# A change to a kernel

A Trainium2 kernel in Tile. Each change is traced through the code before it is run; then its result is given, and at the end why.

## The inputs

From the reference program:

~~~python
D_MODEL = 1024
BATCH = 1
SEQ = 512
DEPTH = 1
D_MIX = D_MODEL
D_HGRN = D_MIX // 2
N_HGRN_HEADS = 4
HGRN_HEAD_DIM = D_HGRN // N_HGRN_HEADS
D_CONV = D_MIX - D_HGRN
N_CONV_GROUPS = 8
CONV_WIDTH = 31
D_FF = 2816
CHUNK = 64
ALPHA = (2.0 * DEPTH) ** 0.25
BETA = (8.0 * DEPTH) ** -0.25
LN_EPS = 1e-5
RMS_EPS = 1e-6
D_IN = 4 * D_HGRN + 2 * D_CONV
kernel_name = 'hgrn2_conformer_conv_hybrid_deepnorm'
_first_inputs = setup_inputs
_narrow_inputs = setup_inputs
~~~

The reference program's inputs, by name, type and shape:

~~~text
x: float32 [1, 512, 1024]
ffn1_w_gate: float32 [1, 1024, 2816]
ffn1_w_up: float32 [1, 1024, 2816]
ffn1_w_down: float32 [1, 2816, 1024]
ln1_g: float32 [1, 1024]
ln1_b: float32 [1, 1024]
w_in: float32 [1, 1024, 3072]
lb_logits: float32 [2, 512]
hgrn_norm_g: float32 [1, 512]
conv_w: float32 [1, 31, 1, 512]
conv_b: float32 [1, 512]
conv_ln_g: float32 [1, 512]
conv_ln_b: float32 [1, 512]
w_out: float32 [1, 1024, 1024]
ln2_g: float32 [1, 1024]
ln2_b: float32 [1, 1024]
ffn2_w_gate: float32 [1, 1024, 2816]
ffn2_w_up: float32 [1, 1024, 2816]
ffn2_w_down: float32 [1, 2816, 1024]
ln3_g: float32 [1, 1024]
ln3_b: float32 [1, 1024]
~~~

## The kernel

This version passes the check below.

~~~python
from collections import deque
from itertools import chain
import concourse.bass as bass
import concourse.tile as tile
from concourse import mybir
from concourse._compat import with_exitstack
from concourse.masks import make_identity
F32 = mybir.dt.float32
F32R = mybir.dt.float32r
U8 = mybir.dt.uint8
AF = mybir.ActivationFunctionType
ALU = mybir.AluOpType
PSUM = bass.MemoryType.PSUM
P = 128
T = 512
D = 1024
FF = 2816
NT = T // P
NK = D // P
NF = FF // P
NH = 4
NC = 4
CW = 31
ALPHA = 2.0 ** 0.25
LN_EPS = 1e-5
RMS_EPS = 1e-6
MASKED = (1, 2, 4, 8)
COPIED = (16, 32, 64)
V_LB, V_CB, V_CG, V_CBB, V_CW = 0, 8, 12, 16, 20
V_N = V_CW + NC * CW
AHEAD = 4
PE = mybir.EngineType.PE
MM3, IDLE, IDLE_NORM = 0.65, 1.9, 2.0
@with_exitstack
def decoder_layer(ctx, tc, x_tok, x_t, vec, bcast, ng, w_gu1, w_d1, w_i, w_g, w_col, w_o, w_gu2, w_d2, out):
    nc = tc.nc
    const = ctx.enter_context(tc.tile_pool(name="const", bufs=1))
    act = ctx.enter_context(tc.tile_pool(name="act", bufs=1))
    parts = ctx.enter_context(tc.tile_pool(name="parts", bufs=6))
    raws = ctx.enter_context(tc.tile_pool(name="raws", bufs=2))
    small = ctx.enter_context(tc.tile_pool(name="small", bufs=4))
    banks = ctx.enter_context(tc.tile_pool(name="banks", bufs=1, space=PSUM))
    def bank(i, *shape):
        return banks.tile([P, *(shape or (512,))], F32, tag=f"bank{i}", name=f"bank{i}")
    def fetch(src, shape, pieces, lo_engine):
        raw = raws.tile([P, 1024], F32, tag="raw", name="raw")
        hi = parts.tile([P, 1024], F32R, tag="whi", name="whi")
        lo = parts.tile([P, 1024], F32R, tag="wlo", name="wlo")
        n = 1024 // pieces
        for s in (slice(i * n, (i + 1) * n) for i in range(pieces)):
            nc.sync.dma_start(out=raw[:, s], in_=src[:, s])
        for s in (slice(i * n, (i + 1) * n) for i in range(pieces)):
            nc.scalar.copy(hi[:, s], raw[:, s])
            lo_engine.tensor_tensor(lo[:, s], raw[:, s], hi[:, s].bitcast(F32), op=ALU.subtract)
        a, b = shape
        return hi.rearrange("p (a b) -> p a b", a=a), lo.rearrange("p (a b) -> p a b", a=a)
    todo, ready = deque(), deque()
    def ahead(n):
        while todo and len(ready) < n:
            ready.append(fetch(*todo.popleft()))
    def plan(srcs, shape, lo_engine, pieces=1):
        todo.extend((s, shape, pieces, lo_engine) for s in srcs)
    def unit():
        ahead(1 + AHEAD)
        return ready.popleft()
    tok, ch = (2, 512), (NK, P)
    plan([w_gu1[f, s] for f in range(2) for s in range(2)], ch, nc.vector, 4)
    plan([w_gu1[f, s] for f in range(2, NF) for s in range(2)], ch, nc.vector)
    plan([w_d1[h, u] for h in range(2) for u in range(NF // 2)], tok, nc.vector)
    plan([w_col[n] for n in (8, 9, 10, 11)], ch, nc.vector)
    plan([w_col[n] for n in (0, 4, 1, 5, 12, 13, 14, 15)], ch, nc.gpsimd)
    plan([w_i[u] for u in range(4)], tok, nc.gpsimd)
    plan([w_col[n] for n in (2, 6, 3, 7)], ch, nc.gpsimd)
    plan([w_g[u] for u in range(4)], tok, nc.gpsimd)
    plan([w_o[h, u] for h in range(2) for u in (2, 3, 0, 1)], tok, nc.gpsimd)
    plan([w_gu2[f, s] for f in range(NF) for s in range(2)], ch, nc.vector)
    plan([w_d2[h, u] for h in range(2) for u in range(NF // 2)], tok, nc.vector)
    def mm3(ps, lh, ll, rh, rl, first, last):
        nc.tensor.matmul(ps, lhsT=lh, rhs=rh, start=first, stop=False)
        nc.tensor.matmul(ps, lhsT=lh, rhs=rl, start=False, stop=False)
        nc.tensor.matmul(ps, lhsT=ll, rhs=rh, start=False, stop=last)
    xh = act.tile([P, NK, T], F32R, name="xh")
    xl = act.tile([P, NK, T], F32R, name="xl")
    xres = [act.tile([P, D], F32, name=f"xres{i}") for i in range(NT)]
    ident = const.tile([P, P], F32, name="ident")
    negh = const.tile([P, 1], F32, name="negh")
    vecs = const.tile([P, V_N], F32, name="vecs")
    lb = const.tile([P, NH], F32, name="lb")
    oml = const.tile([P, NH], F32, name="oml")
    masks = const.tile([P, len(MASKED) + 1, P], U8, name="masks")
    gain = const.tile([P, D], F32, name="gain")
    bias = const.tile([P, D], F32, name="bias")
    def load_gb(i):
        nc.sync.dma_start(out=gain, in_=bcast[2 * i:2 * i + 1, :].broadcast_to([P, D]))
        nc.sync.dma_start(out=bias, in_=bcast[2 * i + 1:2 * i + 2, :].broadcast_to([P, D]))
    def rstd_of(var, eps, n):
        r = small.tile([P, n], F32, tag=f"rstd{n}", name="rstd")
        nc.gpsimd.tensor_scalar(r, var, eps, None, op0=ALU.add)
        nc.gpsimd.tensor_tensor(r, r, negh.broadcast_to([P, n]) if n > 1 else negh, op=ALU.pow)
        return r
    def transposed(i, b):
        for half in range(2):
            ps = bank(b + half, 4, P)
            for j in range(4):
                k = 4 * half + j
                nc.tensor.transpose(ps[:, j, :], xres[i][:, k * P:(k + 1) * P], ident)
            h = xh[:, 4 * half:4 * half + 4, i * P:(i + 1) * P]
            l = xl[:, 4 * half:4 * half + 4, i * P:(i + 1) * P]
            nc.scalar.copy(h, ps)
            nc.vector.tensor_tensor(l, ps, h.bitcast(F32), op=ALU.subtract)
    def scaled(i):
        nc.gpsimd.tensor_scalar(xres[i], xres[i], ALPHA, 1.0, op0=ALU.mult, op1=ALU.mult)
    def rows_out(ks, per, lhs, accs, factor, late, finish):
        n_units = len(ks) // per
        stats = [small.tile([P, 2, 6], F32, tag="stats", name="stats") for _ in range(NT)]
        for half in range(2):
            acc = [bank(b) for b in accs[half]]
            n_late = late if half else 0
            def part(u, hi, lo, i):
                for j in range(per):
                    n = per * u + j
                    h, l = lhs(ks[n])
                    mm3(acc[i], h[:, i * P:(i + 1) * P], l[:, i * P:(i + 1) * P],
                        hi[:, j, :], lo[:, j, :], n == 0, n == len(ks) - 1)
            for u in range(n_units - n_late):
                hi, lo = unit()
                for i in range(NT):
                    part(u, hi, lo, i)
            if n_late:
                ahead(n_late)
                kept = [(u, *unit_now()) for u in range(n_units - n_late, n_units)]
                ahead(6 - n_late)
            for i in range(NT):
                if n_late:
                    for u, hi, lo in kept:
                        part(u, hi, lo, i)
                    if i == NT - 1:
                        ahead(6)
                z = xres[i][:, half * 512:(half + 1) * 512]
                nc.vector.scalar_tensor_tensor(z, acc[i], factor, z, op0=ALU.mult, op1=ALU.add)
                nc.vector.bn_stats(stats[i][:, half, :], z)
                if half == 1:
                    mv = small.tile([P, 2], F32, tag="mv", name="mv")
                    nc.vector.bn_aggr(mv, stats[i])
                    r = rstd_of(mv[:, 1:2], LN_EPS, 1)
                    for c in range(2):
                        s = slice(c * 512, (c + 1) * 512)
                        nc.vector.scalar_tensor_tensor(xres[i][:, s], xres[i][:, s], mv[:, 0:1], gain[:, s],
                                                       op0=ALU.subtract, op1=ALU.mult)
                    for c in range(2):
                        s = slice(c * 512, (c + 1) * 512)
                        nc.vector.scalar_tensor_tensor(xres[i][:, s], xres[i][:, s], r, bias[:, s],
                                                       op0=ALU.mult, op1=ALU.add)
                    finish(i)
    def unit_now():
        return ready.popleft()
    def columns(ps, hi, lo, sl=slice(0, T)):
        for k in range(NK):
            mm3(ps[:, sl], hi[:, k, :], lo[:, k, :], xh[:, k, sl], xl[:, k, sl], k == 0, k == NK - 1)
    def four_halved(pp):
        ahead(4)
        us = [unit_now() for _ in range(4)]
        for t in range(2):
            for ps, (hi, lo) in zip(pp, us):
                columns(ps, hi, lo, slice(256 * t, 256 * (t + 1)))
        ahead(AHEAD)
    def ffn(finish, interleaved, halved, late):
        with tc.tile_pool(name="ffn", bufs=1) as fp, tc.tile_pool(name="ffn2", bufs=2) as fp2:
            hh = fp.tile([P, NF, T], F32R, name="hh")
            hl = fp.tile([P, NF, T], F32R, name="hl")
            def evacuate(f, pg, pu):
                s = fp2.tile([P, T], F32, tag="s", name="s")
                nc.scalar.activation(s, pg, AF.Silu)
                nc.vector.tensor_tensor(s, pu, s, op=ALU.mult)
                nc.scalar.copy(hh[:, f, :], s)
                nc.vector.tensor_tensor(hl[:, f, :], s, hh[:, f, :].bitcast(F32), op=ALU.subtract)
            start = 0
            if interleaved:
                us = [unit() for _ in range(4)]
                pp = [bank(i) for i in range(4)]
                for k in range(NK):
                    for ps, (hi, lo) in zip(pp, us):
                        mm3(ps, hi[:, k, :], lo[:, k, :], xh[:, k, :], xl[:, k, :], k == 0, k == NK - 1)
                evacuate(0, *pp[:2])
                evacuate(1, *pp[2:])
                start = 2
            elif halved:
                pp = [bank(i) for i in range(4)]
                four_halved(pp)
                evacuate(0, *pp[:2])
                evacuate(1, *pp[2:])
                start = 2
            for f in range(start, NF):
                pp = []
                for s in range(2):
                    hi, lo = unit()
                    ps = bank(2 * (f % 2) + s)
                    columns(ps, hi, lo)
                    pp.append(ps)
                evacuate(f, *pp)
            rows_out(range(NF), 2, lambda k: (hh[:, k, :], hl[:, k, :]),
                     ((4, 5, 6, 7), (0, 1, 2, 3)), 0.5, late, finish)
    with tc.tile_pool(name="first", bufs=4) as fst:
        for k in range(NK):
            r = fst.tile([P, T], F32, tag="xr", name="xr")
            nc.scalar.dma_start(out=r, in_=x_t[:, k, :])
            nc.scalar.copy(xh[:, k, :], r)
            nc.vector.tensor_tensor(xl[:, k, :], r, xh[:, k, :].bitcast(F32), op=ALU.subtract)
            if k == 0:
                ahead(2)
            elif k == 1:
                ahead(4)
        make_identity(nc, ident)
        nc.gpsimd.memset(negh, -0.5)
        nc.gpsimd.dma_start(out=vecs, in_=vec)
        for i in range(NT):
            nc.gpsimd.dma_start(out=xres[i], in_=x_tok[i])
            scaled(i)
        l0, l1 = vecs[:, V_LB:V_LB + NH], vecs[:, V_LB + NH:V_LB + 2 * NH]
        mx = fst.tile([P, NH], F32, name="mx")
        e = fst.tile([P, 2, NH], F32, name="e")
        nc.vector.tensor_tensor(mx, l0, l1, op=ALU.max)
        nc.vector.tensor_tensor(e[:, 0, :], l0, mx, op=ALU.subtract)
        nc.vector.tensor_tensor(e[:, 1, :], l1, mx, op=ALU.subtract)
        nc.scalar.activation(e, e, AF.Exp)
        nc.vector.tensor_tensor(mx, e[:, 0, :], e[:, 1, :], op=ALU.add)
        nc.vector.reciprocal(mx, mx)
        nc.vector.tensor_tensor(lb, e[:, 0, :], mx, op=ALU.mult)
        nc.vector.tensor_scalar(oml, lb, -1.0, 1.0, op0=ALU.mult, op1=ALU.add)
        ones = fst.tile([P, P], F32, name="ones")
        nc.gpsimd.memset(ones, 1.0)
        mf = fst.tile([P, P], F32, name="mf")
        for n, m in enumerate(MASKED):
            nb = P // (2 * m)
            pat = mf.rearrange("p (b h m) -> p b h m", b=nb, h=2)
            nc.gpsimd.affine_select(out=pat, in_=ones.rearrange("p (b h m) -> p b h m", b=nb, h=2),
                                    pattern=[[-2 * m, nb], [0, 2], [0, m]], compare_op=ALU.is_ge,
                                    fill=0.0, base=0, channel_multiplier=1)
            nc.gpsimd.affine_select(out=pat, in_=pat,
                                    pattern=[[2 * m, nb], [0, 2], [0, m]], compare_op=ALU.is_ge,
                                    fill=0.0, base=m - 1, channel_multiplier=-1)
            nc.gpsimd.affine_select(out=pat, in_=pat,
                                    pattern=[[0, nb], [1, 2], [0, m]], compare_op=ALU.is_gt,
                                    fill=0.0, base=0, channel_multiplier=0)
            nc.gpsimd.tensor_copy(masks[:, n, :], mf)
        nc.gpsimd.tensor_copy(masks[:, len(MASKED), :], ident)
    load_gb(0)
    def after(i):
        transposed(i, 4)
        scaled(i)
    ffn(after, True, False, 4)
    with tc.tile_pool(name="mix", bufs=1) as mp, tc.tile_pool(name="mix2", bufs=2) as mp2:
        load_gb(1)
        fq = mp.tile([P, NH, T], F32, name="fq")
        qk = [mp.tile([P, 2, 2, T], F32, name=f"qk{i}") for i in range(2)]
        v = mp.tile([P, NT, 512], F32, name="v")
        gs = mp.tile([P, NT, 512], F32, name="gs")
        c = mp.tile([P, NC, T], F32, name="c")
        ngb = mp.tile([P, 512], F32, name="ngb")
        diag = [mp.tile([P, NT, P], F32, name=f"diag{i}") for i in range(2)]
        off = [mp.tile([P, 768], F32, name=f"off{i}") for i in range(2)]
        ot = mp.tile([P, NT, NH, P], F32, name="ot")
        ss = mp.tile([P, NT, NH], F32, name="ss")
        nc.gpsimd.dma_start(out=ngb, in_=ng.broadcast_to([P, 512]))
        for d in diag:
            nc.gpsimd.memset(d, 0.0)
        at = {(0, 1): 0, (0, 2): 1, (0, 3): 2, (1, 2): 3, (1, 3): 4, (2, 3): 5}
        turn = [0]
        def next_bank():
            turn[0] ^= 1
            return bank(6 + turn[0])
        def rows(evac):
            ahead(4)
            us = [unit_now() for _ in range(4)]
            for i in range(NT):
                ps = next_bank()
                for u, (hi, lo) in enumerate(us):
                    for j in range(2):
                        k = 2 * u + j
                        mm3(ps, xh[:, k, i * P:(i + 1) * P], xl[:, k, i * P:(i + 1) * P],
                            hi[:, j, :], lo[:, j, :], k == 0, k == NK - 1)
                        yield MM3
                if i == NT - 1:
                    ahead(AHEAD)
                evac(i, ps)
        def cols(evac):
            hi, lo = unit()
            ps = next_bank()
            for k in range(NK):
                mm3(ps, hi[:, k, :], lo[:, k, :], xh[:, k, :], xl[:, k, :], k == 0, k == NK - 1)
                yield MM3
            evac(ps)
        def run(steps):
            for _ in steps:
                pass
        def weave(main, fill):
            owed = 0.0
            for idle in main:
                owed += idle
                while owed > 0.0:
                    t = next(fill, None)
                    if t is None:
                        owed = 0.0
                        break
                    owed -= t
        def value(i, ps):
            nc.scalar.copy(v[:, i, :], ps)
        def gate(i, ps):
            nc.scalar.activation(gs[:, i, :], ps, AF.Sigmoid)
            nc.gpsimd.tensor_tensor(gs[:, i, :], gs[:, i, :], ngb, op=ALU.mult)
        def forget_query(h):
            def forget(ps):
                s = mp2.tile([P, T], F32, tag="t", name="sg")
                nc.scalar.activation(s, ps, AF.Sigmoid)
                f = fq[:, h, :]
                nc.vector.tensor_scalar(f, s, oml[:, h:h + 1], lb[:, h:h + 1], op0=ALU.mult, op1=ALU.add)
                nc.vector.tensor_scalar(qk[h // 2][:, 1, h % 2, :], f, -1.0, 1.0, op0=ALU.mult, op1=ALU.add)
            def query(ps):
                nc.scalar.copy(qk[h // 2][:, 0, h % 2, :], ps)
            return chain(cols(forget), cols(query))
        us = {}
        def gate_of(n, pg):
            s = mp2.tile([P, T], F32, tag="t", name="sg")
            nc.scalar.activation(s, pg, AF.Sigmoid)
            us[n] = mp.tile([P, T + CW - 1], F32, tag=f"u{n}", name="u")
            nc.gpsimd.memset(us[n][:, 0:CW - 1], 0.0)
            return s
        def value_of(n, s, pv):
            nc.vector.tensor_tensor(us[n][:, CW - 1:], pv, s, op=ALU.mult)
        def gated(n):
            got = []
            yield from cols(lambda ps: got.append(gate_of(n, ps)))
            yield from cols(lambda ps: value_of(n, got[0], ps))
        def convolve(ns):
            accs = {n: bank(2 + n % 2) for n in ns}
            for n in ns:
                nc.vector.tensor_scalar(accs[n], us[n][:, 0:T], vecs[:, V_CW + n * CW:V_CW + n * CW + 1],
                                        vecs[:, V_CB + n:V_CB + n + 1], op0=ALU.mult, op1=ALU.add)
            for j in range(1, CW):
                for n in ns:
                    w = V_CW + n * CW + j
                    nc.vector.scalar_tensor_tensor(accs[n], us[n][:, j:j + T], vecs[:, w:w + 1], accs[n],
                                                   op0=ALU.mult, op1=ALU.add)
            for n in ns:
                nc.scalar.copy(c[:, n, :], accs[n])
        nbank = {0: (4, 0), 1: (5, 1)}
        def scores(hp):
            x = qk[hp]
            xf = x.rearrange("p a h t -> p (a h t)")
            q, k = x[:, 0], x[:, 1]
            def score(n, h):
                ps = bank(nbank[h][n % 2], NT, P)
                for g in range(NT):
                    sl = slice(g * P, (g + 1) * P)
                    nc.tensor.matmul(ps[:, g, :], lhsT=k[:, h, sl], rhs=q[:, h, sl], start=True, stop=True)
                return ps
            both = [score(0, h) for h in range(2)]
            f = fq[:, 2 * hp:2 * hp + 2, :]
            nc.vector.tensor_tensor(q, q, f, op=ALU.mult)
            for h in range(2):
                nc.vector.copy_predicated(diag[h], masks[:, len(MASKED):, :].broadcast_to([P, NT, P]), both[h])
            yield IDLE
            tot = f.rearrange("p h t -> p (h t)")
            for n, m in enumerate(MASKED + COPIED + (128, 256)):
                if m <= 64:
                    both = [score(n + 1, h) for h in range(2)]
                else:
                    both = [bank(nbank[h][(n + 1) % 2], NT, P) for h in range(2)]
                for h, ps in enumerate(both):
                    if m == 128:
                        for g in (0, 2):
                            nc.tensor.matmul(ps[:, g, :], lhsT=k[:, h, g * P:(g + 1) * P],
                                             rhs=q[:, h, (g + 1) * P:(g + 2) * P], start=True, stop=True)
                    elif m == 256:
                        for g in (0, 1):
                            nc.tensor.matmul(ps[:, 2 * g:2 * g + 2, :], lhsT=k[:, h, g * P:(g + 1) * P],
                                             rhs=q[:, h, 256:512], start=True, stop=True)
                if m < 256:
                    nb = 2 * T // (2 * m)
                    ov = bass.AP(tensor=xf.tensor, offset=xf.offset + m,
                                 ap=[list(xf.ap[0]), [2 * T - m, 2], [2 * m, nb], [1, m]])
                    tv = bass.AP(tensor=tot.tensor, offset=tot.offset,
                                 ap=[list(tot.ap[0]), [1, 2], [2, nb], [0, m]])
                    nc.vector.tensor_tensor(ov, ov, tv, op=ALU.mult)
                if m < 128:
                    tt = tot.rearrange("p (b two) -> p b two", two=2)
                    t2 = mp2.tile([P, 512], F32, tag="tot", name="tot")[:, 0:nb]
                    nc.vector.tensor_tensor(t2, tt[:, :, 0], tt[:, :, 1], op=ALU.mult)
                    tot = t2
                for h, ps in enumerate(both):
                    if m in MASKED:
                        nc.vector.copy_predicated(diag[h], masks[:, n:n + 1, :].broadcast_to([P, NT, P]), ps)
                    elif m <= 64:
                        for b in range(0, P, 2 * m):
                            nc.scalar.copy(diag[h][b:b + m, :, b + m:b + 2 * m], ps[b:b + m, :, b + m:b + 2 * m])
                    elif m == 128:
                        nc.scalar.copy(off[h][:, 0:P], ps[:, 0, :])
                        nc.scalar.copy(off[h][:, 5 * P:6 * P], ps[:, 2, :])
                    else:
                        nc.scalar.copy(off[h][:, P:5 * P], ps.rearrange("p a b -> p (a b)"))
                yield IDLE
        def values(hp):
            for h in range(2):
                ps = bank(nbank[h][0], NT, P)
                for i in range(NT):
                    for j in range(i + 1):
                        s = diag[h][:, i, :] if i == j else off[h][:, at[j, i] * P:(at[j, i] + 1) * P]
                        nc.tensor.matmul(ps[:, i, :], lhsT=s, rhs=v[:, j, (2 * hp + h) * P:(2 * hp + h + 1) * P],
                                         start=(j == 0), stop=(j == i))
                nc.scalar.copy(ot[:, :, 2 * hp + h, :], ps)
                for i in range(NT):
                    sq = mp2.tile([P, P], F32, tag="sq", name="sq")
                    nc.scalar.activation(sq, ps[:, i, :], AF.Square, accum_out=ss[:, i, 2 * hp + h:2 * hp + h + 1])
        def norm_gate(hp, b):
            hs = slice(2 * hp, 2 * hp + 2)
            ms = small.tile([P, NT, 2], F32, tag="ms", name="ms")
            nc.vector.tensor_scalar(ms, ss[:, :, hs], 1.0 / P, None, op0=ALU.mult)
            r = rstd_of(ms.rearrange("p a b -> p (a b)"), RMS_EPS, 2 * NT)
            for h in range(2):
                n = 2 * hp + h
                for i in range(NT):
                    nc.vector.scalar_tensor_tensor(ot[:, i, n, :], ot[:, i, n, :], r[:, 2 * i + h:2 * i + h + 1],
                                                   gs[:, i, n * P:(n + 1) * P], op0=ALU.mult, op1=ALU.mult)
                ps = bank(b[h], NT, P)
                for i in range(NT):
                    nc.tensor.transpose(ps[:, i, :], ot[:, i, n, :], ident)
                flat = ps.rearrange("p a b -> p (a b)")
                nc.scalar.copy(ah[:, n, :], flat)
                nc.vector.tensor_tensor(al[n], flat, ah[:, n, :].bitcast(F32), op=ALU.subtract)
        def conv_norm():
            for i in range(NT):
                ps = bank(2, 4, P)
                for n in range(NC):
                    nc.tensor.transpose(ps[:, n, :], c[:, n, i * P:(i + 1) * P], ident)
                yield IDLE_NORM
                stt = small.tile([P, 6], F32, tag="cst", name="cst")
                nc.vector.bn_stats(stt, ps.rearrange("p a b -> p (a b)"))
                mv = small.tile([P, 2], F32, tag="mv", name="mv")
                nc.vector.bn_aggr(mv, stt)
                r = rstd_of(mv[:, 1:2], LN_EPS, 1)
                cn = mp2.tile([P, 4, P], F32, tag="t", name="cn")
                nc.vector.tensor_scalar(cn, ps, mv[:, 0:1], r, op0=ALU.subtract, op1=ALU.mult)
                p2 = bank(3, 4, P)
                for n in range(NC):
                    nc.tensor.transpose(p2[:, n, :], cn[:, n, :], ident)
                nc.scalar.copy(c[:, :, i * P:(i + 1) * P], p2)
            for n in range(NC):
                nc.scalar.activation(c[:, n, :], c[:, n, :], AF.Silu, bias=vecs[:, V_CBB + n:V_CBB + n + 1],
                                     scale=vecs[:, V_CG + n:V_CG + n + 1])
                nc.scalar.copy(bh[:, n, :], c[:, n, :])
                nc.vector.tensor_tensor(bl[:, n, :], c[:, n, :], bh[:, n, :].bitcast(F32), op=ALU.subtract)
        first = [bank(i) for i in (6, 7, 0, 1)]
        four_halved(first)
        for n in (0, 1):
            value_of(n, gate_of(n, first[2 * n]), first[2 * n + 1])
        run(forget_query(0))
        run(forget_query(1))
        with tc.manual_schedule(engines={PE}):
            fill = chain(gated(2), gated(3), rows(value))
            weave(scores(0), fill)
            run(fill)
            values(0)
            run(forget_query(2))
            run(forget_query(3))
            fill = rows(gate)
            weave(scores(1), fill)
            convolve((0, 1))
            convolve((2, 3))
            values(1)
            ah = mp.tile([P, NH, T], F32R, tag="qk0", name="ah")
            al = [mp.tile([P, T + CW - 1], F32R, tag=f"u{h}", name=f"al{h}")[:, 0:T] for h in range(NH)]
            bh = mp.tile([P, NC, T], F32R, tag="fq", name="bh")
            bl = mp.tile([P, NC, T], F32R, tag="qk1", name="bl")
            weave(conv_norm(), fill)
            run(fill)
            norm_gate(0, (0, 1))
            norm_gate(1, (4, 5))
        def after_mix(i):
            transposed(i, 6)
            scaled(i)
        rows_out((4, 5, 6, 7, 0, 1, 2, 3), 2,
                 lambda k: (ah[:, k, :], al[k]) if k < NH else (bh[:, k - NH, :], bl[:, k - NH, :]),
                 ((2, 3, 6, 7), (0, 1, 4, 5)), 1.0, 4, after_mix)
    load_gb(2)
    def store(i):
        for c in range(2):
            s = slice(c * 512, (c + 1) * 512)
            nc.sync.dma_start(out=out[i * P:(i + 1) * P, s], in_=xres[i][:, s])
    ffn(store, False, True, 4)
def kernel(**inputs):
    import numpy as np
    import concourse.bacc as bacc
    from concourse.bass_utils import run_bass_kernel_spmd
    a = {n: np.asarray(v) for n, v in inputs.items()}
    def gate_up(g, u):
        w = np.stack([g[0], u[0]]).reshape(2, NK, P, NF, P)
        return w.transpose(3, 0, 2, 1, 4).reshape(NF, 2, P, NK * P)
    def down(w, n):
        return w.reshape(n, 2, P, 2, 512).transpose(3, 0, 2, 1, 4).reshape(2, n, P, 1024)
    def rows(w):
        return w.reshape(4, 2, P, 512).transpose(0, 2, 1, 3).reshape(4, P, 1024)
    x = a["x"][0]
    w_in = a["w_in"][0]
    wq, wf, wi, wg, wv, wc = (w_in[:, 512 * i:512 * (i + 1)] for i in range(6))
    both = np.stack([wc.reshape(D, NC, P), wv.reshape(D, NC, P)], 2).reshape(D, D)
    col = np.concatenate([wf, wq, both], 1).reshape(NK, P, 16, P).transpose(2, 1, 0, 3).reshape(16, P, NK * P)
    per = lambda v: v.reshape(-1, P).T
    vec = np.concatenate(
        [per(a["lb_logits"].reshape(-1)), per(a["conv_b"]), per(a["conv_ln_g"]), per(a["conv_ln_b"]),
         a["conv_w"].reshape(CW, NC, P).transpose(2, 1, 0).reshape(P, NC * CW)], 1)
    arrays = {
        "x_tok": x.reshape(NT, P, D),
        "x_t": x.reshape(T, NK, P).transpose(2, 1, 0),
        "vec": vec,
        "bcast": np.concatenate([a[n] for n in ("ln1_g", "ln1_b", "ln2_g", "ln2_b", "ln3_g", "ln3_b")], 0),
        "ng": a["hgrn_norm_g"].reshape(1, 512),
        "w_gu1": gate_up(a["ffn1_w_gate"], a["ffn1_w_up"]),
        "w_d1": down(a["ffn1_w_down"][0], NF // 2),
        "w_i": rows(wi),
        "w_g": rows(wg),
        "w_col": col,
        "w_o": down(a["w_out"][0], NC),
        "w_gu2": gate_up(a["ffn2_w_gate"], a["ffn2_w_up"]),
        "w_d2": down(a["ffn2_w_down"][0], NF // 2),
    }
    arrays = {n: np.ascontiguousarray(v) for n, v in arrays.items()}
    nc = bacc.Bacc("TRN2", target_bir_lowering=False, num_devices=1)
    args = [nc.dram_tensor(n, v.shape, mybir.dt.from_np(v.dtype), kind="ExternalInput").ap() for n, v in arrays.items()]
    res = nc.dram_tensor("out", (T, D), F32, kind="ExternalOutput").ap()
    with tile.TileContext(nc) as tc:
        decoder_layer(tc, *args, res)
    r = run_bass_kernel_spmd(nc, [arrays], core_ids=[0])
    return r.results[0]["out"].reshape(1, T, D)
~~~

## The check

Each version is built for the chip and then run in the instruction-level simulator with its race detector on. The run must end, and the outputs must be finite and agree with the reference within bounds. A version can fail by a data race, a semaphore race, a deadlock, NaN or inf, wrong values, a read of memory that it has not written, or a refusal by the build. The simulator fills memory that was never written with NaN and refuses most reads of bytes that still belong to an earlier tile. Tile gives a tile its slot at its first write; tiles of one tag take their slots in the order in which the code first writes them, while other ready work may be reordered; a deadlock over slots is found when the kernel is built. The race detector takes semaphore waits and drains, with what follows from them, as order. Queue order serves between TensorE's matmuls and transposes, except in the row-tile case below; on another engine it does not order a compute instruction's write after an earlier compute instruction's read, whatever the distance. It also counts as data races, when nothing orders them, two engines on one PSUM bank and 32-partition quadrant, reads included; two matmuls from different row tiles of one tiling mode into one bank and quadrant; and two Pool instructions in which different Q7 cores both read or both write the same 16 partitions, the cores being counted from each operand's start partition. A wait on an engine's compute instruction covers its earlier compute instructions. Most reads of SBUF or PSUM bytes last written under another tensor's name are refused, padding included.

## Change 1, to the kernel above

~~~diff
--- before.py
+++ after.py
@@ -409,7 +409,7 @@
                                          start=(j == 0), stop=(j == i))
                 nc.scalar.copy(ot[:, :, 2 * hp + h, :], ps)
                 for i in range(NT):
-                    sq = mp2.tile([P, P], F32, tag="sq", name="sq")
+                    sq = mp.tile([P, P], F32, tag="sq", name="sq")
                     nc.scalar.activation(sq, ps[:, i, :], AF.Square, accum_out=ss[:, i, 2 * hp + h:2 * hp + h + 1])
         def norm_gate(hp, b):
             hs = slice(2 * hp, 2 * hp + 2)
@@ -462,19 +462,25 @@
             values(0)
             run(forget_query(2))
             run(forget_query(3))
-            fill = rows(gate)
-            weave(scores(1), fill)
             convolve((0, 1))
             convolve((2, 3))
-            values(1)
             ah = mp.tile([P, NH, T], F32R, tag="qk0", name="ah")
             al = [mp.tile([P, T + CW - 1], F32R, tag=f"u{h}", name=f"al{h}")[:, 0:T] for h in range(NH)]
             bh = mp.tile([P, NC, T], F32R, tag="fq", name="bh")
-            bl = mp.tile([P, NC, T], F32R, tag="qk1", name="bl")
-            weave(conv_norm(), fill)
+            bl = mp.tile([P, NC, T], F32R, name="bl")
+            fill = rows(gate)
+            norm = conv_norm()
+            def both_norms():
+                for n, idle in enumerate(scores(1)):
+                    if n >= 4:
+                        next(norm, None)
+                    yield idle
+            weave(both_norms(), fill)
+            run(norm)
             run(fill)
+            values(1)
             norm_gate(0, (0, 1))
-            norm_gate(1, (4, 5))
+        norm_gate(1, (4, 5))
         def after_mix(i):
             transposed(i, 6)
             scaled(i)
~~~

### Trace

1. The diff, hunk by hunk.
 - `sq` moves from `mp2` (two slots) to `mp` (one slot).
 - `fill = rows(gate)`, `weave(scores(1), fill)` and `values(1)` leave their old places, so `convolve` now follows `forget_query(3)` directly.
 - `ah`, `al` and `bh` keep their tags (`qk0`, `u0`..`u3`, `fq`), but their `tile()` calls now come before `scores(1)`.
 - `bl` loses `tag="qk1"` and gets its own slot of 4·512·4 = 8192 B.
 - `both_norms` drives `conv_norm` (banks 2, 3) from inside `scores(1)` (banks 4, 0, 5, 1), with `fill` on banks 6, 7.
 - `values(1)` follows `run(fill)`. `norm_gate(1, (4, 5))` leaves the `manual_schedule` block.

2. `sq`: eight ScalarE writes per `values` call, `nc.scalar.activation(sq, ps[:, i, :], AF.Square, accum_out=...)`. No line reads `sq`. With one slot each write follows the previous tile's release, which Tile orders. The useful output is `ss`, with a distinct column per (i, head). Only overlap is lost.

3. The generator count. `scores` yields once after stage 0, then once for each of nine sizes (1, 2, 4, 8, 16, 32, 64, 128, 256): ten yields, n = 0..9. `next(norm, None)` runs at n = 4..9, six times. `conv_norm` yields four times. So n=4 emits the transposes of i=0; n=5 finishes i=0 and transposes i=1; n=7 transposes i=3; n=8 finishes i=3 and emits the whole Silu/`bh`/`bl` loop; n=9 gets None. `run(norm)` then does nothing. n=8 is the yield after m=128, so one stage of `scores(1)`, m=256, is emitted after `bh` and `bl` are written.

4. Does `bh` overwrite `fq` while `scores(1)` still needs it? `fq` is read by `nc.vector.tensor_tensor(q, q, f, op=ALU.mult)`, and through `tot = f.rearrange(...)` by the m=1 stage. In that stage `tot = t2` rebinds `tot` to an `mp2` tile, so m=2 and later read no `fq`. The last `fq` access therefore belongs to the code before n=1, and `bh`'s first write comes at n=8. The early `tile()` call does not take the slot; the first write does, after the release that depends on those VectorE reads. No later line touches `fq`.

5. `bl` and `qk1`: the m=256 stage reads `k[:, h, ...]` and `q[:, h, 256:512]` of `qk[1]` after n=8. Had `bl` kept tag `qk1`, its write would need a release that depends on later code. The new line `bl = mp.tile([P, NC, T], F32R, name="bl")` gives it another slot, and no other tile is named `bl`, so its write needs no such release.

6. `ah` on `qk0`: `qk[0]` was last read in `scores(0)`, since `forget_query(2)` and `(3)` write `qk[h // 2]` = `qk[1]`. `ah` is first written in `norm_gate(0)`. `al` on `u0`..`u3`: the last reads are in `convolve((0, 1))` and `((2, 3))`, before `scores(1)`. Both are clear.

7. Space. The extra 8 KiB needs a sum in bytes per partition.
 - const: 512 + 4 + 576 + 16 + 16 + 640 + 4096 + 4096 = 9956; with 32 B padding 10016.
 - act: 16384·2 + 4·4096 = 49152. parts: 2·6·4096 = 49152. raws: 8192.
 - small, padded: (32+32+64+32+32+32)·4 = 896.
 - Outer total: 117408.
 - mp: fq 8192, qk 16384, v, gs, c 24576, ngb 2048, diag 4096, off 6144, ot 8192, ss 64, u 4·2176 = 8704, bl 8192, sq 512; sum 87104.
 - mp2: `t` 4096, `tot` 4096; sum 8192.
 - Mix: 95296. Grand total 212704.
 The Trainium skill's SBUF page gives 224 KiB active less 16 KiB of descriptor scratch, about 208 KiB = 212992. The remainder is 288 B. With `sq` left in `mp2` the total would be 213216, over the limit, so the first hunk is what makes it fit. The feed-forward phase (117408 + 94208 = 211616) already sits close. Any small reservation not printed would have to stay under 288 B; the lines do not show one.

8. PSUM. During the weave `scores(1)` holds 4, 0, 5, 1, `conv_norm` 2 and 3, `rows(gate)` 6 and 7: disjoint. Banks 2 and 3 previously held `convolve` accumulators, whose last read is `nc.scalar.copy(c[:, n, :], accs[n])`; the tag has one slot, so the transposes wait. `conv_norm` keeps `ps` on bank 2 across its yield, and the next `bank(2)` comes after its reads. The PSUM page warns that two engines on one bank and quadrant collide; Tile's release waits keep successive users apart.

9. Deadlock under manual PE order? PE reaches the i=0 transposes at n=4 and waits for `convolve`, whose VectorE instructions precede `scores(1)` in code and need nothing from it. Tag `t`: `cn(2)` needs the slot of `cn(0)`, whose transposes are earlier in PE order. `tot`: each `t2` is read by the next stage only, with two slots. Every slot request looks back in code order.

10. Weights for `rows(gate)`: after `forget_query(3)`, `ready` holds four units, the `w_g` ones, so its `ahead(4)` adds none. It yields 32 times at 0.65 = 20.8 against 10·1.9 = 19 owed, so about 30 are woven and `run(fill)` emits the rest. `ahead(AHEAD)` then starts the first four `w_o` units: two into free slots out of six, two after the `w_g` matmuls. No slot is awaited from later code.

11. Are the moved reads written first? `values(1)` reads `diag`, `off` (last written at m=256) and `v`, all earlier. `norm_gate` reads `gs`, complete after `run(fill)`, and `ss` after `values(1)`. The closures see `bh` and `bl` assigned before the first `next(norm, None)`. `diag` is rewritten by `scores(1)` after `values(0)` read it.

12. `norm_gate(1, (4, 5))` outside the block: its transposes may be reordered among the `rows_out` matmuls. Half 0 uses banks 2, 3, 6, 7; half 1 takes 0, 1, 4, 5 by later first writes on the same tags. `ks` starts with 4..7 (`bh`, `bl`), and matmuls on `ah[:, 2..3]` carry dependencies on the ScalarE and VectorE writes. Order is kept by data.

13. Weighing: arithmetic is unchanged and every reuse looks backward. The riskiest new access is `bh` over `fq` inside `scores(1)`, closed by `tot = t2` in the m=1 stage. The remaining risk is a build refusal for space, with 288 B to spare. The forecast is a pass.

Verdict before the run: it passes the check (chance of passing: 83 in 100).

### Result

The version passed the check.

## Why change 1 passed

A near version was refused by the build:

~~~text
ValueError: Not enough space for pool "mix2" with 9 kb per partition, max_allocated=0 in MemoryType.SB. There was 8.625 kb per partition left
  Pool allocated at kernel.py:252
  line 537, in kernel: decoder_layer(tc, *args, res)
~~~

From that version to this one:

~~~diff
--- before.py
+++ after.py
@@ -410,5 +410,5 @@
                 nc.scalar.copy(ot[:, :, 2 * hp + h, :], ps)
                 for i in range(NT):
-                    sq = mp2.tile([P, P], F32, tag="sq", name="sq")
+                    sq = mp.tile([P, P], F32, tag="sq", name="sq")
                     nc.scalar.activation(sq, ps[:, i, :], AF.Square, accum_out=ss[:, i, 2 * hp + h:2 * hp + h + 1])
         def norm_gate(hp, b):
~~~

SBUF space is where this could most easily have broken. The untagged `bl = mp.tile([P, NC, T], F32R, name="bl")` adds 4·512·4 = 8192 B per partition to pool `mix`, which leaves little room for `mix2`.

The line that keeps it right is `sq = mp.tile([P, P], F32, tag="sq", name="sq")`. In the near version `sq` came from `mp2`, which has `bufs=2`. Tag `t` took 4096 B, `tot` 4096 B and `sq` 1024 B, together 9216 B. That is the message's 9 kb, against 8.625 kb (8832 B) left, so it was 384 B short. In the one-slot pool `mp`, `sq` takes 512 B. By that count 8320 B remain and `mix2` needs 8192 B, a margin of 128 B.

One slot is enough for `sq`, because no line reads it. The useful result goes to `ss` through `accum_out`, and Tile orders each new write after the previous tile's release.

The early-looking reuse of `fq` by `bh` also holds. The m=1 stage rebinds `tot` with `tot = t2`, and `bh` is first written only when `next(norm, None)` runs for n=8.

The rule, that all slots of the open pools must fit in a partition, comes from the message; the SBUF page's roughly 208 KiB agrees with it.

On a chip. No chip run of this version is shown, and a pass in the simulator leaves that open.

The trace in hindsight. The forecast was right, and step 7 decided it: it found that `sq` left in `mp2` would exceed the limit. One number there is false. "The remainder is 288 B" should be 128 B. Its own sums leave 212992 − 117408 − 86592 = 8992 B for `mix2` in the near version, but the message says 8832 B, so 160 B more are taken than the printed tiles account for. The step had allowed for such an unprinted reservation, and the pass settles that doubt. Step 13 ranked the `bh` reuse as the riskiest access, although it also kept space as the remaining risk. The other counts, ten yields, six calls of `next` and 32 steps of `rows`, hold on recount.

To carry over. When a change gives a tile its own slot instead of a shared tag, add up every open pool in bytes, with the largest tile of each tag, with its 32 B padding, times the tag's `bufs`. A scratch tile that nothing reads can sit in a one-slot pool.
